# A change to a kernel

A Trainium2 kernel in Tile. Each change is traced through the code before it is run; then its result is given, and at the end why.

## The inputs

From the reference program:

~~~python
D_MODEL = 2048
BATCH = 1
SEQ = 256
DEPTH = 2
GRID_W = 64
CTX_LEN = 256
EXPAND = 2
D_INNER = EXPAND * D_MODEL
A_WIDTH = D_INNER // 2
H_A = 8
DV_A = A_WIDTH // H_A
DK_A = DV_A // 2
QK_WIDTH = H_A * DK_A
B_WIDTH = D_INNER - A_WIDTH
G_B = 8
GB_DIM = B_WIDTH // G_B
EVEN_IN = 2 * QK_WIDTH + 2 * A_WIDTH + 2 * B_WIDTH
C_WIDTH = D_INNER
ODD_IN = 4 * C_WIDTH
CONV_W = 3
CHUNK = 128
ROPE_BASE = 10000.0
EPS = 1e-6
N_EVEN = (DEPTH + 1) // 2
N_ODD = DEPTH // 2
kernel_name = "hybrid_retnet_fnet_shortconv_prefix_dit"
_drawn_inputs = setup_inputs
def setup_inputs(seed: int = 0) -> dict:
    key = jax.random.key(seed)
    ks = jax.random.split(key, 15)
    def nrm(k, shape, scale):
        return jax.random.normal(k, shape, jnp.float32) * scale
    base = jnp.asarray(np.log(-np.log1p(-2.0 ** (-5.0 - np.arange(H_A)))), jnp.float32)
    return {
        'x': nrm(ks[0], (BATCH, SEQ, D_MODEL), 1.0),
        'c': nrm(ks[1], (BATCH, D_MODEL), 1.0),
        'ctx': nrm(ks[2], (BATCH, CTX_LEN, D_MODEL), 1.0),
        'c_ctx': nrm(ks[3], (D_MODEL,), 1.0),
        'ada_w': nrm(ks[4], (DEPTH, D_MODEL, 3 * D_MODEL), 0.5 * D_MODEL ** -0.5),
        'ada_b': nrm(ks[5], (DEPTH, 3 * D_MODEL), 0.02),
        'norm_w': 1.0 + nrm(ks[6], (DEPTH, D_MODEL), 0.02),
        'ev_w_in': nrm(ks[7], (N_EVEN, D_MODEL, EVEN_IN), D_MODEL ** -0.5),
        'ret_decay_logit': base[None, None, :] + nrm(ks[8], (N_EVEN, 2, H_A), 0.1),
        'fno_w': nrm(ks[9], (N_EVEN, G_B, GB_DIM, GB_DIM), GB_DIM ** -0.5),
        'ev_w_out': nrm(ks[10], (N_EVEN, D_INNER, D_MODEL), D_INNER ** -0.5),
        'od_w_in': nrm(ks[11], (N_ODD, D_MODEL, ODD_IN), D_MODEL ** -0.5),
        'conv_w': nrm(ks[12], (N_ODD, CONV_W, C_WIDTH), CONV_W ** -0.5),
        'od_w_out': nrm(ks[13], (N_ODD, C_WIDTH, D_MODEL), C_WIDTH ** -0.5),
        'final_norm_w': 1.0 + nrm(ks[14], (D_MODEL,), 0.02),
    }
def setup_inputs(seed=0):
    import zlib
    import numpy as np
    out = dict(_drawn_inputs(seed))
    spreads = {}
    factors = {'norm_w': 4.967, 'final_norm_w': 2.785}
    for name, (base, spread) in spreads.items():
        noise = np.random.default_rng([zlib.crc32(name.encode()), seed]).standard_normal(out[name].shape)
        drawn = base * np.exp(spread * noise) if base else spread * noise
        out[name] = __import__('jax').numpy.asarray(drawn.astype(out[name].dtype))
    for name, factor in factors.items():
        out[name] = (out[name] * factor).astype(out[name].dtype)
    return out
~~~

## The kernel

This version passes the check below.

~~~python
from contextlib import ExitStack
import numpy as np
import concourse.bass as bass
from concourse import mybir
F32 = mybir.dt.float32
F32R = mybir.dt.float32r
AF = mybir.ActivationFunctionType
ALU = mybir.AluOpType
AX = mybir.AxisListType
D = 2048
T = 256
H = 8
DK = 128
P = 128
EPS = 1e-6
C_C, C_CC, C_AB0, C_NW0, C_ABG, C_NW1, C_FNW, C_LOG, C_CV, C_SEL = 0, 16, 32, 64, 80, 144, 160, 176, 192, 288
N_COLS = 290
K_D, K_CK, K_SK, K_CQ, K_SQ = 0, 512, 768, 1024, 1280
N_CST = 1536
def body(tc, a, out):
    nc = tc.nc
    es = ExitStack()
    with es:
        const = es.enter_context(tc.tile_pool(name="const", bufs=1))
        acts = es.enter_context(tc.tile_pool(name="acts", bufs=1))
        wp = es.enter_context(tc.tile_pool(name="wp", bufs=3))
        pp = es.enter_context(tc.tile_pool(name="pp", bufs=3, space=bass.MemoryType.PSUM))
        ap = es.enter_context(tc.tile_pool(name="ap", bufs=2, space=bass.MemoryType.PSUM))
        def psum(name):
            return pp.tile([P, 2, 512], F32, tag="ps", name=name)
        def bank(name):
            return ap.tile([P, 512], F32, tag="bk", name=name)
        def act_tile(tag, name):
            return acts.tile([P, 2, 512], F32R, tag=tag, name=name)
        def mm(o, l, r, start, stop):
            nc.tensor.matmul(o, l, r, start=start, stop=stop, skip_group_check=True)
        def sub(o, x, hi):
            nc.vector.tensor_tensor(o, x, hi.bitcast(F32), op=ALU.subtract)
        def mul(o, x, y):
            nc.vector.tensor_tensor(o, x, y, op=ALU.mult)
        def add(o, x, y):
            nc.vector.tensor_tensor(o, x, y, op=ALU.add)
        def dif(o, x, y):
            nc.vector.tensor_tensor(o, x, y, op=ALU.subtract)
        cols = const.tile([P, N_COLS], F32, name="cols")
        nc.sync.dma_start(cols[:], a["cols"])
        ones = const.tile([P, P], F32, name="ones")
        nc.vector.memset(ones[:], 1.0)
        eps = const.tile([P, 1], F32, name="eps")
        nc.vector.memset(eps[:], EPS)
        gv = const.tile([P, 64], F32, name="gv")
        mods = const.tile([P, 64], F32, name="mods")
        lg = const.tile([P, 48], F32, name="lg")
        sc32 = const.tile([P, 16, 32], F32, name="sc32")
        def load_raw(src):
            raw = wp.tile([P, 2048], F32, tag="raw", name="raw")
            nc.sync.dma_start(raw[:], src)
            return raw
        def slot():
            return (wp.tile([P, 512], F32R, tag="whi", bufs=6, name="whi")[:],
                    wp.tile([P, 512], F32R, tag="wlo", bufs=6, name="wlo")[:])
        def cut(x, hi, lo):
            nc.scalar.copy(hi, x)
            sub(lo, x, hi)
        def split_w(raw, spare=None):
            parts = []
            for pc in range(4):
                w = tuple(t[:] for t in spare()) if spare and pc == 3 else slot()
                cut(raw[:, pc * 512:(pc + 1) * 512], *w)
                parts.append(w)
            return parts
        tasks, stages = [], []
        turn = [0]
        quiet = [False]
        often = [True]
        def bg():
            if quiet[0]:
                return
            turn[0] ^= 1
            if tasks and (turn[0] or often[0]):
                tasks.pop(0)()
        def hook():
            if stages:
                f = stages.pop(0)
                if f is not None:
                    f()
        LOW = "L0 H0 L1 H1 L2 H2 L3 H3".split()
        HIGH = "H0 L0 H1 L1 H2 L2 H3 L3".split()
        FOURS = "H0 H1 H2 H3 L0 L1 L2 L3".split()
        SETTLE, AFTER = (HIGH, FOURS), (HIGH, LOW)
        def group_t(wd, i0, nkt, streams, orders=(LOW, LOW)):
            ps = [psum("gT") for _ in streams]
            last = nkt * 8 - 1
            for kt in range(nkt):
                raw = load_raw(wd[i0 + kt])
                bg()
                for pc, (hi, lo) in enumerate(split_w(raw)):
                    todo = orders[kt + pc > 0]
                    seen = set()
                    for what, j in ((x[0], int(x[1])) for x in todo):
                        k2, m = j // 2, j % 2
                        kc, c0 = kt * 8 + pc * 2 + k2, j * 128
                        n = 512 if what == "H" else 256
                        w = (hi if what == "H" else lo)[:, c0:c0 + 128]
                        for t, st in zip(ps, streams):
                            mm(t[:, m, 0:n], w, st[kc // 2][:, kc % 2, 0:n], kc == 0 and j not in seen,
                               kc == last and j in seen)
                        seen.add(j)
                    if pc % 2:
                        hook()
            return ps
        def group_d(wd, i0, nkt, x):
            t = bank("gD")
            for kt in range(nkt):
                raw = load_raw(wd[i0 + kt])
                bg()
                for pc, (hi, lo) in enumerate(split_w(raw)):
                    for k2 in range(2):
                        kc = kt * 8 + pc * 2 + k2
                        xh, xl = x[kc // 2][:, kc % 2, 0:256], x[kc // 2][:, kc % 2, 256:512]
                        for m in range(2):
                            c0 = k2 * 256 + m * 128
                            o = t[:, m * 256:m * 256 + 256]
                            mm(o, hi[:, c0:c0 + 128], xh, kc == 0 and m == 0, False)
                            mm(o, hi[:, c0:c0 + 128], xl, False, False)
                            mm(o, lo[:, c0:c0 + 128], xh, False, kc == nkt * 8 - 1)
            return t
        def group_n(wd, i0, streams):
            ps = [psum("gN") for _ in streams]
            for kt in range(4):
                raw = load_raw(wd[i0 + kt])
                bg()
                for pc, (hi, lo) in enumerate(split_w(raw)):
                    kc = kt * 4 + pc
                    fst, lst = kc == 0, kc == 15
                    for t, st in zip(ps, streams):
                        x = st[kc // 2]
                        for m in range(2):
                            xh = x[:, kc % 2, m * 128:m * 128 + 128]
                            xl = x[:, kc % 2, 256 + m * 128:256 + m * 128 + 128]
                            mm(t[:, m, :], xh, hi, fst, False)
                            mm(t[:, m, :], xl, hi, False, False)
                            mm(t[:, m, :], xh, lo, False, lst)
                    if pc % 2:
                        hook()
            return ps
        def lr(pool, t, name="t2", bufs=5, ring=5):
            r = pool.tile([P, 2, 256], F32, tag="t2", bufs=ring, name="lr_r")
            nc.scalar.copy(r[:], t[:, :, 256:512])
            s = pool.tile([P, 2, 256], F32, tag=name, bufs=bufs, name=name)
            add(s[:], t[:, :, 0:256], r[:])
            return s
        def rstd_bc(pool, ps_sum, n):
            r = pool.tile([P, 256], F32, tag="rstd", bufs=2, name="rstd")
            nc.scalar.activation(r[:], ps_sum, AF.Sqrt, bias=eps[:], scale=1.0 / n)
            nc.vector.reciprocal(r[:], r[:])
            return r
        def modulate(pool, dst, x, col, shift, rs):
            t = pool.tile([P, 256], F32, tag="modt", bufs=3, name="modt")
            nc.vector.scalar_tensor_tensor(t[:], x, col, rs[:], op0=ALU.mult, op1=ALU.mult)
            nc.scalar.activation(dst[:, 0:256], t[:], AF.Identity, bias=shift)
            nc.vector.scalar_tensor_tensor(dst[:, 256:512], t[:], shift, dst[:, 0:256].bitcast(F32),
                                           op0=ALU.add, op1=ALU.subtract)
        def split_act(dst, y):
            nc.scalar.copy(dst[:, :, 0:256], y)
            sub(dst[:, :, 256:512], y, dst[:, :, 0:256])
        hx = [act_tile(f"hx{e}", f"hx{e}") for e in range(8)]
        hc = [act_tile(f"c{e}", f"hc{e}") for e in range(8)]
        r_es = ExitStack()
        rp = r_es.enter_context(tc.tile_pool(name="ret", bufs=1))
        xT = [acts.tile([P, 4, 256], F32, tag=f"a{q}", name=f"xT{q}") for q in range(4)]
        cT = [acts.tile([P, 4, 256], F32, tag=f"a{4 + q}", name=f"cT{q}") for q in range(4)]
        def load_x(tiles, src):
            for q in range(4):
                nc.sync.dma_start(tiles[q][:], src[:, q * 4:q * 4 + 4, :])
        def load_ada(e):
            got = []
            for kq in range(4):
                src = a["ada0"][e * 4 + kq]
                if kq % 2:
                    raw = (rp.tile([P, 2048], F32, tag="v", bufs=1, name="raw") if kq == 1
                           else wp.tile([P, 2048], F32, tag="scb", bufs=1, name="raw"))
                    nc.sync.dma_start(raw[:], src)
                else:
                    raw = load_raw(src)
                got.append(raw)
            return got
        def norm_sums(tiles, rs, ps):
            acc = rp.tile([P, 4, 256], F32, tag="m4", bufs=2, name="nacc")
            for q in range(4):
                if q == 0:
                    nc.scalar.square(acc[:], tiles[q][:])
                    continue
                sq = rp.tile([P, 4, 256], F32, tag="m4", bufs=2, name="sq4")
                nc.scalar.square(sq[:], tiles[q][:])
                add(acc[:], acc[:], sq[:])
            add(acc[:, 0:2, :], acc[:, 0:2, :], acc[:, 2:4, :])
            for k in range(2):
                mm(ps[:, 0:256], ones[:], acc[:, k, :], k == 0, k == 1)
            nc.scalar.activation(rs[:], ps[:, 0:256], AF.Sqrt, bias=eps[:], scale=1.0 / D)
            nc.vector.reciprocal(rs[:], rs[:])
        scol = const.tile([P, 32], F32, name="scol")
        nc.scalar.activation(scol[:], cols[:, C_C:C_C + 32], AF.Silu)
        nc.vector.tensor_copy(sc32[:, :, 0:16], scol[:, 0:16].unsqueeze(2).to_broadcast([P, 16, 16]))
        nc.vector.tensor_copy(sc32[:, :, 16:32], scol[:, 16:32].unsqueeze(2).to_broadcast([P, 16, 16]))
        nc.vector.tensor_scalar(cols[:, C_AB0:C_AB0 + 16], cols[:, C_AB0:C_AB0 + 16], 1.0, None, op0=ALU.add)
        rs_x = rp.tile([P, 256], F32, tag="rstd", bufs=2, name="rs_x")
        rs_c = rp.tile([P, 256], F32, tag="rstd", bufs=2, name="rs_c")
        load_x(xT, a["xT"])
        pk, pvx, pvc = psum("pk"), psum("pvx"), psum("pvc")
        norm_sums(xT, rs_x, pvx[:, 0, :])
        gp, pq = bank("gemv"), bank("pq")
        def gemv(raw, kq):
            for t in range(4):
                mm(gp[32 * t:32 * t + 32, :], sc32[:, kq * 4 + t, :], raw[:, t * 512:t * 512 + 512], kq == 0, kq == 3)
        def gather():
            gs = rp.tile([P, 512], F32, tag="cst", name="gs")
            nc.vector.tensor_copy(gs[:], gp[:])
            return gs
        def modulation(e, gs):
            for n in range(4):
                mm(gp[:, 2 * n:2 * n + 2], gs[:, n * 128:n * 128 + 128], cols[:, C_SEL:C_SEL + 2], True, True)
            md = rp.tile([P, 4, 2], F32, tag="md", bufs=2, name="md")
            add(md[:, 0:2, :], gp[:, 0:4].rearrange("p (n s) -> p n s", s=2),
                cols[:, C_AB0 + 2 * e:C_AB0 + 2 * e + 2].unsqueeze(2).to_broadcast([P, 2, 2]))
            add(md[:, 2:4, :], gp[:, 4:8].rearrange("p (n s) -> p n s", s=2),
                cols[:, C_AB0 + 16 + 2 * e:C_AB0 + 18 + 2 * e].unsqueeze(2).to_broadcast([P, 2, 2]))
            mul(md[:, 0:2, :], md[:, 0:2, :],
                cols[:, C_NW0 + 2 * e:C_NW0 + 2 * e + 2].unsqueeze(2).to_broadcast([P, 2, 2]))
            return md
        def mod_stream(e, md, s):
            dst, src, rs = ((hx, xT, rs_x), (hc, cT, rs_c))[s]
            for k2 in range(2):
                kc = 2 * e + k2
                modulate(rp, dst[e][:, k2, :], src[kc // 4][:, kc % 4, :], md[:, k2, s:s + 1],
                         md[:, 2 + k2, s:s + 1], rs)
        def main_k(e, k2, w):
            hi, lo = w
            kc = 2 * e + k2
            for x, blocks in ((hx[e], kq_x), (hc[e], k_c)):
                xh, xl = x[:, k2, 0:256], x[:, k2, 256:512]
                for c0, t, m in blocks:
                    o = t[:, m * 256:m * 256 + 256]
                    mm(o, hi[:, c0:c0 + 128], xh, kc == 0 and m == 0, False)
                    mm(o, hi[:, c0:c0 + 128], xl, False, False)
                    mm(o, lo[:, c0:c0 + 128], xh, False, kc == 15)
        def main_v(e, k2, w):
            hi, lo = w
            kc = 2 * e + k2
            for x, t in ((hx[e], pvx), (hc[e], pvc)):
                for m in range(2):
                    xh, xl = x[:, k2, m * 128:m * 128 + 128], x[:, k2, 256 + m * 128:256 + m * 128 + 128]
                    mm(t[:, m, :], xh, hi, kc == 0, False)
                    mm(t[:, m, :], xl, hi, False, False)
                    mm(t[:, m, :], xh, lo, False, kc == 15)
        kq_x = [(0, pk[:, 0, :], 0), (128, pk[:, 0, :], 1), (256, pq, 0), (384, pq, 1)]
        k_c = [(0, pk[:, 1, :], 0), (128, pk[:, 1, :], 1)]
        def prepare(e, raws):
            for kq in range(4):
                gemv(raws[kq], kq)
            return modulation(e, gather())
        def spare():
            return (rp.tile([P, 512], F32R, tag="sga", bufs=2, name="whi"),
                    rp.tile([P, 512], F32R, tag="ot", bufs=2, name="wlo"))
        mds = [prepare(0, load_ada(0))]
        mod_stream(0, mds[0], 0)
        wraw = load_raw(a["w0s"][0])
        load_x(cT, a["ctxT"])
        norm_sums(cT, rs_c, pvc[:, 0, :])
        mod_stream(0, mds[0], 1)
        mds.append(prepare(1, load_ada(1)))
        mod_stream(1, mds[1], 0)
        mod_stream(1, mds[1], 1)
        wn = split_w(wraw, spare)
        for e in range(8):
            w = wn
            more = e < 6
            if e < 7:
                wraw = load_raw(a["w0s"][e + 1])
            raws = load_ada(e + 2) if more else None
            main_k(e, 0, w[0])
            if more:
                gemv(raws[0], 0)
            main_v(e, 0, w[1])
            if e < 7:
                wn = split_w(wraw, spare)
            if more:
                gemv(raws[1], 1)
                gemv(raws[2], 2)
            main_k(e, 1, w[2])
            if more:
                gemv(raws[3], 3)
                gs = gather()
            main_v(e, 1, w[3])
            if more:
                md = modulation(e + 2, gs)
                mod_stream(e + 2, md, 0)
                mod_stream(e + 2, md, 1)
        cst = rp.tile([P, N_CST], F32, tag="cst", name="cst")
        nc.sync.dma_start(cst[:], a["cst"])
        scb = wp.tile([P, 2048], F32, tag="scb", bufs=1, name="scb")
        nc.sync.dma_start(scb[:], a["cb"])
        nc.scalar.activation(scb[:], scb[:], AF.Silu)
        def mk_task(j):
            def f():
                raw = load_raw(a["adaT"][j])
                nc.vector.tensor_tensor_reduce(out=raw[:], in0=raw[:], in1=scb[:], scale=1.0, scalar=0.0,
                                               op0=ALU.mult, op1=ALU.add, accum_out=gv[:, j:j + 1])
            return f
        tasks.extend(mk_task(j) for j in range(64))
        nc.scalar.activation(lg[:, 0:16], cols[:, C_LOG:C_LOG + 16], AF.Exp)
        nc.vector.tensor_scalar(lg[:, 16:32], lg[:, 0:16], 256.0 * -1.0, None, op0=ALU.mult)
        nc.vector.tensor_scalar(lg[:, 32:48], lg[:, 0:16], -1.0, None, op0=ALU.mult)
        tabD = cst[:, K_D:K_D + 512]
        def masks(h):
            m = rp.tile([P, 4, 256], F32, tag="m4", bufs=2, name="mask")
            t1 = rp.tile([P, 512], F32, tag="t2", bufs=5, name="mt")
            t2 = rp.tile([P, 512], F32, tag="t2", bufs=5, name="mt")
            mx = m[:, 0:2, :].rearrange("p a b -> p (a b)")
            mc = m[:, 2:4, :].rearrange("p a b -> p (a b)")
            nc.vector.tensor_scalar(t1[:], tabD, 0.0, lg[:, 32 + h:33 + h], op0=ALU.max, op1=ALU.mult)
            nc.vector.tensor_scalar(t2[:], tabD, 0.0, lg[:, 8 + h:9 + h], op0=ALU.min, op1=ALU.mult)
            add(t1[:], t1[:], t2[:])
            nc.scalar.activation(mx, t1[:], AF.Exp)
            nc.scalar.activation(t2[:], tabD, AF.Exp, scale=lg[:, 32 + h:33 + h], bias=lg[:, 16 + h:17 + h])
            nc.scalar.activation(mc, tabD, AF.Exp, scale=lg[:, 8 + h:9 + h], bias=lg[:, 24 + h:25 + h])
            add(mc, mc, t2[:])
            return m
        def rope(t, tag, cc, ss):
            sw = rp.tile([P, 2, 256], F32, tag="t2", bufs=5, name="sw")
            nc.scalar.copy(sw[0:64, :, :], t[64:128, :, :])
            nc.scalar.copy(sw[64:128, :, :], t[0:64, :, :])
            o = rp.tile([P, 2, 256], F32, tag=tag, bufs=1, name=tag)
            mul(o[:], t, cst[:, cc:cc + 256].unsqueeze(1).to_broadcast([P, 2, 256]))
            mul(sw[:], sw[:], cst[:, ss:ss + 256].unsqueeze(1).to_broadcast([P, 2, 256]))
            add(o[:], o[:], sw[:])
            return o
        def retention(hh, m, q, k, kc, v):
            got = {}
            def scores():
                for j2, src in enumerate((k, kc)):
                    S = bank("S")
                    for jc in range(2):
                        mm(S[:, jc * 256:jc * 256 + 256], src[:, hh, jc * 128:jc * 128 + 128], q[:, hh, :], True, True)
                    mx = m[:, 2 * j2:2 * j2 + 2, :].rearrange("p a b -> p (a b)")
                    mul(mx, S[:], mx)
            def values():
                o = got["o"] = bank("o")
                vv = v()
                for e in range(2):
                    for jc in range(4):
                        mm(o[:, e * 256:e * 256 + 256], vv[:, jc, hh * 256 + e * 128:hh * 256 + e * 128 + 128],
                           m[:, jc, :], jc == 0, jc == 3)
                sq = got["sq"] = rp.tile([P, 2, 256], F32, tag="t2", bufs=5, name="sq")
                nc.scalar.square(sq[:], o[:].rearrange("p (e t) -> p e t", e=2))
                add(sq[:, 0, :], sq[:, 0, :], sq[:, 1, :])
            def norm():
                ps = bank("ss")
                mm(ps[:, 0:256], ones[:], got["sq"][:, 0, :], True, True)
                rs = rstd_bc(rp, ps[:, 0:256], 256)
                t = got["t"] = rp.tile([P, 2, 256], F32, tag="ot", bufs=2, name="ot")
                mul(t[:], got["o"][:].rearrange("p (e t) -> p e t", e=2), rs[:].unsqueeze(1).to_broadcast([P, 2, 256]))
            return scores, values, norm, got
        def silu_lr(pool, t, tag, nb=2):
            s = lr(pool, t)
            g = pool.tile([P, 2, 256], F32, tag=tag, bufs=nb, name=tag)
            nc.scalar.activation(g[:], s[:], AF.Silu)
            return g
        hf = [None] * 8
        HF = ["a6", "a7"] + [f"c{e}" for e in range(2, 8)]
        YA = [f"a{e}" for e in range(6)] + ["c0", "c1"]
        def fold_x(pool, e):
            nb = 5 if pool is rp else 4
            s = pool.tile([P, 2, 256], F32, tag="t2", bufs=nb, name="hs")
            add(s[:], hx[e][:, :, 0:256].bitcast(F32), hx[e][:, :, 256:512].bitcast(F32))
            eo = pool.tile([P, 2, 256], F32, tag="t2", bufs=nb, name="eo")
            add(eo[:, :, 1:128], s[:, :, 1:128], s[:, :, 255:128:-1])
            dif(eo[:, :, 129:256], s[:, :, 1:128], s[:, :, 255:128:-1])
            add(eo[:, :, 0:1], s[:, :, 0:1], s[:, :, 128:129])
            dif(eo[:, :, 128:129], s[:, :, 0:1], s[:, :, 128:129])
            hf[e] = act_tile(HF[e], f"hf{e}")
            split_act(hf[e], eo[:])
        w0 = a["w0"]
        iw = [0]
        yA = [None] * 8
        for pr in range(4):
            mk = [masks(2 * pr), masks(2 * pr + 1)]
            vbox = []
            def keys():
                tk, tkc = group_t(w0, iw[0], 2, [hx, hc])
                iw[0] += 2
                return rope(lr(rp, tk)[:], "k", K_CK, K_SK), lr(rp, tkc, "kc", 1)
            def queries():
                tq, = group_t(w0, iw[0], 2, [hx])
                iw[0] += 2
                return rope(lr(rp, tq)[:], "q", K_CQ, K_SQ)
            def values():
                pv = group_n(w0, iw[0], [hx, hc])
                iw[0] += 4
                return pv
            def keep(pv):
                v = rp.tile([P, 4, 512], F32, tag="v", bufs=1, name="v")
                vbox.append(v)
                nc.scalar.copy(v[:, 0:2, :], pv[0][:])
                nc.scalar.copy(v[:, 2:4, :], pv[1][:])
            def heads():
                return [retention(hh, mk[hh], q, k, kc, lambda: vbox[0]) for hh in range(2)]
            if pr == 0:
                kc = rp.tile([P, 2, 256], F32, tag="kc", bufs=1, name="kc")
                nc.scalar.copy(kc[:], pk[:, 1, :].rearrange("p (m t) -> p m t", m=2))
                k = rope(pk[:, 0, :].rearrange("p (m t) -> p m t", m=2), "k", K_CK, K_SK)
                q = rope(pq[:].rearrange("p (m t) -> p m t", m=2), "q", K_CQ, K_SQ)
                h0, h1 = heads()
                stages += [None, h0[0], h1[0], h0[1], h0[2], h1[1], None, h1[2]]
                keep((pvx, pvc))
            elif pr < 3:
                k, kc = keys()
                q = queries()
                h0, h1 = heads()
                stages += [None, h0[0], None, h1[0], None, None, None, None]
                stages += [None, h0[1], None, h0[2], None, h1[1], None, h1[2]]
                keep(values())
            else:
                k, kc = keys()
                stages += [None, lambda: fold_x(rp, 0), None, None, None, lambda: fold_x(rp, 1), None, None]
                keep(values())
                stages += [None, lambda: fold_x(rp, 2), None, lambda: fold_x(rp, 3)]
                quiet[0] = True
                q = queries()
                h0, h1 = heads()
                stages += [h0[0], None, h0[1], h1[0], h0[2], None, h1[1], None]
            sga = []
            for hh in range(2):
                tg, = group_t(w0, iw[0], 2, [hx])
                iw[0] += 2
                sga.append(silu_lr(rp, tg, "sga"))
            if pr == 3:
                h1[2]()
            for hh, hd in enumerate((h0, h1)):
                y = yA[2 * pr + hh] = act_tile(YA[2 * pr + hh], f"yA{2 * pr + hh}")
                t = hd[3]["t"]
                mul(t[:], t[:], sga[hh][:])
                split_act(y, t[:])
        r_es.close()
        f_es = ExitStack()
        fp = f_es.enter_context(tc.tile_pool(name="fou", bufs=1))
        def table(src, n, name):
            tr = fp.tile([P, 512], F32, tag="t2", bufs=4, name="tr")
            nc.sync.dma_start(tr[:, 0:n], src)
            hi = fp.tile([P, n], F32R, name=name + "h")
            lo = fp.tile([P, n], F32R, name=name + "l")
            nc.scalar.copy(hi[:], tr[:, 0:n])
            sub(lo[:], tr[:, 0:n], hi[:])
            return hi, lo
        tab = {}
        def setup_tables():
            th, tl = table(a["dft"][:, 0:512], 512, "t")
            nt = fp.tile([P, 256], F32R, name="nt")
            ntr = fp.tile([P, 512], F32, tag="t2", bufs=4, name="ntr")
            nc.sync.dma_start(ntr[:, 0:256], a["dft"][:, 512:768])
            nc.scalar.copy(nt[:], ntr[:, 0:256])
            ch, cl = table(a["dftc"], 512, "c")
            tab.update(th=th, tl=tl, nt=nt, ch=ch, cl=cl)
        def setup_middle():
            wm = fp.tile([P, 16, 2, 8], F32, tag="t2", bufs=4, name="wm")
            nc.sync.dma_start(wm[:], a["w0m"])
            dm = fp.tile([P, 16, 8], F32, name="dm")
            dif(dm[:], wm[:, :, 0, :], wm[:, :, 1, :])
            dmh = fp.tile([P, 16, 8], F32R, name="dmh")
            dml = fp.tile([P, 16, 8], F32R, name="dml")
            nc.scalar.copy(dmh[:], dm[:])
            sub(dml[:], dm[:], dmh[:])
            tab.update(dm=dm, dmh=dmh, dml=dml)
        e0 = fp.tile([P, 32], F32, name="e0")
        nc.vector.memset(e0[:], 0.0)
        nc.vector.memset(e0[:, 0:1], 1.0)
        rest = fp.tile([P, 1], F32, name="rest")
        nc.vector.memset(rest[:], 1.0)
        nc.vector.memset(rest[0:1, :], 0.0)
        sd = fp.tile([P, 16, 32], F32R, name="sd")
        zero = fp.tile([P, 512], F32, tag="t2", bufs=4, name="zero")
        nc.vector.memset(zero[:], 0.0)
        nc.vector.tensor_copy(sd[:], zero[:].rearrange("p (k c) -> p k c", k=16))
        def ends(e):
            nc.vector.tensor_copy(sd[:, 2 * e:2 * e + 2, 0:1], hf[e][:, :, 128:129].bitcast(F32))
            nc.vector.tensor_copy(sd[:, 2 * e:2 * e + 2, 1:2], hf[e][:, :, 384:385].bitcast(F32))
        for e in range(4):
            ends(e)
        umf = fp.tile([P, 16], F32, name="umf")
        nc.vector.memset(umf[:], 0.0)
        umh = fp.tile([P, 16], F32R, name="umh")
        uml = fp.tile([P, 16], F32R, name="uml")
        zero4 = fp.tile([P, 4], F32, name="zero4")
        nc.vector.memset(zero4[:], 0.0)
        ys = yA + [None] * 8
        def mm3(o, x, y, start, stop):
            mm(o, x[0], y[0], start, False)
            mm(o, x[1], y[0], False, False)
            mm(o, x[0], y[1], False, stop)
        def middle():
            dm, dmh, dml = tab["dm"], tab["dmh"], tab["dml"]
            pm = bank("pm")
            for kc in range(16):
                x = hf[kc // 2]
                mm3(pm[:, 0:8], (x[:, kc % 2, 0:128], x[:, kc % 2, 256:384]), (dmh[:, kc, :], dml[:, kc, :]),
                    kc == 0, kc == 15)
            dx = fp.tile([P, 16, 1], F32, name="dx")
            add(dx[:], sd[:, :, 0:1].bitcast(F32), sd[:, :, 1:2].bitcast(F32))
            pr = fp.tile([P, 16, 8], F32, tag="t2", bufs=4, name="pr")
            mul(pr[:], dm[:], dx[:].to_broadcast([P, 16, 8]))
            cr = fp.tile([P, 8], F32, name="cr")
            nc.vector.tensor_reduce(cr[:], pr[:].rearrange("p k g -> p g k"), axis=AX.X, op=ALU.add)
            mm(pm[0:32, 8:16], e0[:], cr[:], True, True)
            nc.scalar.copy(umf[:, 0:8], pm[:, 0:8])
            nc.scalar.copy(umf[0:32, 8:16], pm[0:32, 8:16])
            nc.scalar.copy(umh[:], umf[:])
            sub(uml[:], umf[:], umh[:])
        class half:
            def __init__(self, hf):
                self.hf, self.pu = hf, None
            def fold(self, kc):
                if kc % 2 == 0:
                    self.raw = load_raw(a["w0u"][self.hf * 8 + kc // 2])
                r = self.raw[:].rearrange("p (k s c) -> p k s c", k=2, s=2)[:, kc % 2, :, :]
                self.w = []
                for op in (add, dif):
                    x = fp.tile([P, 512], F32, tag="ef", bufs=2, name="ef")
                    op(x[:], r[:, 0, :], r[:, 1, :])
                    self.w.append(slot())
                    cut(x[:], *self.w[-1])
            def step(self, kc):
                if self.pu is None:
                    self.pu, self.pd = psum("pu"), bank("pd")
                    self.fold(0)
                k2, w = kc % 2, self.w
                x = hf[kc // 2]
                for s in range(2):
                    c0 = s * 128
                    mm3(self.pu[:, s, :], (x[:, k2, c0:c0 + 128], x[:, k2, 256 + c0:384 + c0]), w[s], kc == 0, kc == 15)
                mm(self.pd[0:32, :], sd[:, kc, :], w[0][0], kc == 0, False)
                mm(self.pd[0:32, :], sd[:, kc, :], w[0][1], False, kc == 15)
                if kc < 15:
                    self.fold(kc + 1)
                else:
                    self.finish()
            def finish(self):
                ds = fp.tile([P, 512], F32, tag="t2", bufs=4, name="ds")
                nc.scalar.copy(ds[0:32, :], self.pd[0:32, :])
                mm(self.pd[0:32, :], e0[0:32, :], ds[0:32, :], True, True)
                h = self.h = fp.tile([P, 2, 512], F32R, tag="uh", name="uh")
                l = self.l = fp.tile([P, 2, 512], F32R, tag="ul", name="ul")
                p = self.pu
                cut(p[:, 0, :], h[:, 0, :], l[:, 0, :])
                nc.scalar.activation(h[:, 1, :], p[:, 1, :], AF.Copy, scale=rest[:])
                nc.vector.scalar_tensor_tensor(l[:, 1, :], p[:, 1, :], rest[:], h[:, 1, :].bitcast(F32),
                                               op0=ALU.mult, op1=ALU.subtract)
                for t in (h, l):
                    t0 = t[:, 1, :].rearrange("p (g c) -> p g c", g=4)[:, :, 0:1]
                    nc.vector.tensor_copy(t0, zero4[:].unsqueeze(2))
                cut(self.pd[0:1, :], h[0:1, 1, :], l[0:1, 1, :])
        def fourier(g, u):
            got = {}
            j = (g % 4) * 128
            def split_bank(ps, name):
                hi = fp.tile([P, 2, 256], F32R, tag=name + "h", name=name + "h")
                lo = fp.tile([P, 2, 256], F32R, tag=name + "l", name=name + "l")
                p2 = ps[:].rearrange("p (a c) -> p a c", a=2)
                nc.scalar.copy(hi[:], p2)
                sub(lo[:], p2, hi[:])
                return hi, lo
            def load():
                wr = got["wr"] = fp.tile([P, 512], F32, tag="wr", bufs=1, name="wr")
                nc.sync.dma_start(wr[:], a["fno"][g].rearrange("p a c -> p (a c)"))
            def tables():
                wgh, wgl = slot()
                cut(got["wr"][:], wgh, wgl)
                ch, cl = tab["ch"], tab["cl"]
                pz = bank("pz")
                for r in range(2):
                    for c2 in range(2):
                        c0 = c2 * 256 + r * 128
                        mm3(pz[:, r * 256:r * 256 + 256], (ch[:, c0:c0 + 128], cl[:, c0:c0 + 128]),
                            (wgh[:, c2 * 256:c2 * 256 + 256], wgl[:, c2 * 256:c2 * 256 + 256]), c2 == 0, c2 == 1)
                got["z"] = split_bank(pz, "z")
            def tokens():
                mh, ml, kh, kl = umh[:, g:g + 1], uml[:, g:g + 1], umh[:, 8 + g:9 + g], uml[:, 8 + g:9 + g]
                eh, el = u.h[:, 0, j:j + 128], u.l[:, 0, j:j + 128]
                oh, ol = u.h[:, 1, j:j + 128], u.l[:, 1, j:j + 128]
                th, tl, nt = tab["th"], tab["tl"], tab["nt"]
                pP = bank("pP")
                po = pP[:, 0:256]
                mm3(po, (eh, el), (th[:, 0:256], tl[:, 0:256]), True, False)
                mm(po, oh, nt[:], False, False)
                mm(po, ol, nt[:], False, True)
                po, p0 = pP[:, 256:512], pP[0:1, 256:512]
                mm3(po, (oh, ol), (th[:, 256:512], tl[:, 256:512]), True, False)
                mm3(p0, (mh, ml), (th[:, 0:256], tl[:, 0:256]), False, False)
                mm(p0, kh, nt[:], False, False)
                mm(p0, kl, nt[:], False, True)
                got["p"] = split_bank(pP, "p")
            def product():
                (zh, zl), (ph, pl) = got["z"], got["p"]
                py = got["y"] = bank("py")
                for d in range(2):
                    for r in range(2):
                        mm3(py[:, d * 256:d * 256 + 256], [t[:, r, d * 128:d * 128 + 128] for t in (zh, zl)],
                            (ph[:, r, :], pl[:, r, :]), r == 0, r == 1)
            def gate():
                y = fp.tile([P, 2, 256], F32, tag="t2", bufs=4, name="yf")
                mul(y[:], got["y"][:].rearrange("p (d t) -> p d t", d=2), sgb[g][:])
                ys[8 + g] = act_tile(f"hx{g}", f"yB{g}")
                split_act(ys[8 + g], y[:])
            return load, tables, tokens, product, gate
        sgb = [None] * 8
        def gate_of(g):
            tg, = group_t(a["w0g"], 2 * g, 2, [hx if g < 4 else hf])
            s = lr(fp, tg, bufs=4, ring=4)
            sgb[g] = fp.tile([P, 2, 256], F32, tag="sgb", bufs=4, name="sgb")
            if g < 4:
                nc.scalar.activation(sgb[g][:], s[:], AF.Silu)
                return
            n = fp.tile([P, 2, 256], F32, tag="t2", bufs=4, name="un")
            add(n[:, :, 0:128], s[:, :, 0:128], s[:, :, 128:256])
            dif(n[:, :, 128:129], s[:, :, 0:1], s[:, :, 128:129])
            dif(n[:, :, 129:256], s[:, :, 127:0:-1], s[:, :, 255:128:-1])
            nc.scalar.activation(sgb[g][:], n[:], AF.Silu, scale=0.5)
        u0, u1 = half(0), half(1)
        gs = [fourier(g, u0 if g < 4 else u1) for g in range(8)]
        def both(*fs):
            def f():
                for x in fs:
                    x()
            return f
        def folds(kc):
            def f():
                if kc % 2 == 0 and kc < 8:
                    fold_x(fp, 4 + kc // 2)
                    ends(4 + kc // 2)
            return f
        def steps(*kcs):
            def f():
                for kc in kcs:
                    u0.step(kc)
                    folds(kc)()
            return f
        stages += [None, None, None, steps(0), steps(1), steps(2), steps(3, 4), steps(5), steps(6), steps(7, 8), steps(9),
                   steps(10), steps(11, 12), both(steps(13), setup_tables), both(steps(14), setup_middle), both(steps(15), gs[0][0])]
        for g in range(4):
            gate_of(g)
        stages += [both(lambda kc=kc: u1.step(kc), *((middle,) if kc == 0 else ()), gs[kc // 4][kc % 4 + 1],
                        *((gs[kc // 4 + 1][0],) if kc % 4 == 1 else ()))
                   for kc in range(16)]
        for g in range(4, 8):
            gate_of(g)
        g4, g5, g6, g7 = gs[4:]
        g4[1]()
        g5[0]()
        g4[2]()
        stages += [both(g4[3], g5[1], g6[0], g5[2]), both(g4[4], g5[3], g6[1], g7[0], g6[2]),
                   both(g5[4], g6[3], g7[1], g7[2]), both(g6[4], g7[3]), g7[4]]
        quiet[0] = often[0] = False
        t_out, = group_t(a["w0o"], 0, 4, [ys])
        f_es.close()
        def finish_mods(first, last):
            while len(tasks) > 64 - last:
                tasks.pop(0)()
            add(mods[:, first:last], gv[:, first:last], cols[:, C_ABG + first:C_ABG + last])
        finish_mods(0, 16)
        l1 = es.enter_context(tc.tile_pool(name="l1", bufs=1))
        x1 = [l1.tile([P, 2, 256], F32, name=f"x1_{b}") for b in range(8)]
        def project(wd, xs, gcol, xin, acc, first=None, post=None):
            def res(b, m, v, src):
                nc.vector.scalar_tensor_tensor(x1[b][:, m, :], v, mods[:, gcol + 2 * b + m:gcol + 2 * b + m + 1],
                                               src[:, m, :], op0=ALU.mult, op1=ALU.add)
            tot = None
            for b in range(8):
                src = xin(b)
                quiet[0] = b >= 7 - (post is not None)
                if b < 7:
                    t = first if b == 0 and first is not None else group_t(wd, 4 * b, 4, [xs], *({1: (SETTLE,), 2: (AFTER,)}.get(b, ())))[0]
                    s = lr(l1, t)
                    for m in range(2):
                        res(b, m, s[:, m, :], src)
                    if b == 0:
                        nc.scalar.square(acc[:], x1[b][:])
                    else:
                        sq = l1.tile([P, 2, 256], F32, tag="t2", bufs=5, name="sq")
                        nc.scalar.square(sq[:], x1[b][:])
                        add(acc[:], acc[:], sq[:])
                    for m in range(2 if post is not None else 0):
                        nc.scalar.activation(x1[b][:, m, :], x1[b][:, m, :], AF.Copy,
                                             scale=cols[:, post + 2 * b + m:post + 2 * b + m + 1])
                else:
                    t = group_d(wd, 4 * b, 4, xs)
                    tot = bank("tot")
                    for m in range(2):
                        mm(tot[:, 0:256], ones[:], acc[:, m, :], m == 0, False)
                    warm = l1.tile([P, 1], F32, tag="warm", name="warm")
                    nc.scalar.activation(warm[:], acc[:, 0, 0:1], AF.Sqrt)
                    sq = l1.tile([P, 2, 256], F32, tag="t2", bufs=5, name="sq")
                    for m in range(2):
                        res(b, m, t[:, m * 256:m * 256 + 256], src)
                        nc.scalar.square(sq[:, m, :], x1[b][:, m, :])
                        mm(tot[:, 0:256], ones[:], sq[:, m, :], False, m == 1)
            return rstd_bc(l1, tot[:, 0:256], D)
        def reload(b):
            xr = l1.tile([P, 2, 256], F32, tag="t2", bufs=5, name="xr")
            nc.sync.dma_start(xr[:], a["xT"][:, 2 * b:2 * b + 2, :])
            return xr
        acc0 = l1.tile([P, 2, 256], F32, tag="acc", name="acc0")
        rs1 = project(a["w0o"], ys, 0, reload, acc0, t_out)
        finish_mods(16, 48)
        nc.vector.scalar_tensor_tensor(mods[:, 16:32], mods[:, 16:32], 1.0, cols[:, C_NW1:C_NW1 + 16],
                                       op0=ALU.add, op1=ALU.mult)
        h1 = [act_tile(HF[e], f"h1_{e}") for e in range(8)]
        for kc in range(16):
            modulate(l1, h1[kc // 2][:, kc % 2, :], x1[kc // 2][:, kc % 2, :], mods[:, 16 + kc:17 + kc],
                     mods[:, 32 + kc:33 + kc], rs1)
        w1 = a["w1"]
        y1 = []
        for b in range(16):
            tcg, = group_t(w1, b * 8, 2, [h1], *((SETTLE,) if b in (1, 2) else ()))
            scg = lr(l1, tcg, "scg", 2)
            txt, = group_t(w1, b * 8 + 2, 2, [h1], *((AFTER,) if b in (1, 2) else ()))
            z = lr(l1, txt, "z", 2)
            mul(z[:], z[:], scg[:])
            cv = l1.tile([P, 2, 256], F32, tag="cv", bufs=2, name="cv")
            for m in range(2):
                w = [cols[:, C_CV + j * 32 + 2 * b + m:C_CV + j * 32 + 2 * b + m + 1] for j in range(3)]
                z4 = z[:, m, :].rearrange("p (r w) -> p r w", w=64)
                c4 = cv[:, m, :].rearrange("p (r w) -> p r w", w=64)
                nc.vector.tensor_scalar(cv[:, m, :], z[:, m, :], w[1], None, op0=ALU.mult)
                nc.vector.scalar_tensor_tensor(c4[:, :, 1:64], z4[:, :, 0:63], w[0], c4[:, :, 1:64],
                                               op0=ALU.mult, op1=ALU.add)
                nc.vector.scalar_tensor_tensor(c4[:, :, 0:63], z4[:, :, 1:64], w[2], c4[:, :, 0:63],
                                               op0=ALU.mult, op1=ALU.add)
            tbg, = group_t(w1, b * 8 + 4, 2, [h1])
            sbg = lr(l1, tbg)
            mul(cv[:], cv[:], sbg[:])
            tg, = group_t(w1, b * 8 + 6, 2, [h1])
            sg = silu_lr(l1, tg, "t2", 5)
            mul(cv[:], cv[:], sg[:])
            y1.append(act_tile(YA[b] if b < 8 else f"hx{b - 8}", f"y1_{b}"))
            split_act(y1[b], cv[:])
            quiet[0] = False
        finish_mods(48, 64)
        acc1 = l1.tile([P, 2, 256], F32, tag="acc", name="acc1")
        rs2 = project(a["w1o"], y1, 48, lambda b: x1[b], acc1, post=C_FNW)
        for b in range(8):
            o = l1.tile([P, 2, 256], F32, tag="t2", bufs=5, name="fo")
            if b < 7:
                mul(o[:], x1[b][:], rs2[:].unsqueeze(1).to_broadcast([P, 2, 256]))
            else:
                for m in range(2):
                    nc.vector.scalar_tensor_tensor(o[:, m, :], x1[b][:, m, :], cols[:, C_FNW + 14 + m:C_FNW + 15 + m],
                                                   rs2[:], op0=ALU.mult, op1=ALU.mult)
            nc.sync.dma_start(out[:, 2 * b:2 * b + 2, :], o[:])
def _tile_t(w):
    k = w.shape[0] // 1024
    return w.reshape(k, 8, P, 256).transpose(0, 2, 1, 3).reshape(k, P, 2048)
def _tile_n(w):
    return w.reshape(4, 4, P, 512).transpose(0, 2, 1, 3).reshape(4, P, 2048)
def _col(v):
    return v.reshape(-1, P).T
def _layout(i):
    f = {n: np.asarray(v) for n, v in i.items()}
    ada, w0, w1 = f["ada_w"], f["ev_w_in"][0], f["od_w_in"][0]
    ab = f["ada_b"]
    a = {}
    a["xT"] = f["x"][0].T.reshape(16, P, T).transpose(1, 0, 2)
    a["ctxT"] = f["ctx"][0].T.reshape(16, P, T).transpose(1, 0, 2)
    conv = np.concatenate([_col(f["conv_w"][0, j]) for j in range(3)], axis=1)
    sel = np.zeros((P, 2), np.float32)
    sel[0::32, 0] = 1.0
    sel[16::32, 1] = 1.0
    a["cols"] = np.concatenate([
        _col(f["c"][0]), _col(f["c_ctx"]), _col(ab[0, D:2 * D]), _col(ab[0, 0:D]), _col(f["norm_w"][0]),
        _col(ab[0, 2 * D:]), _col(ab[1, D:2 * D]), _col(ab[1, 0:D]), _col(ab[1, 2 * D:]),
        _col(f["norm_w"][1]), _col(f["final_norm_w"]),
        np.broadcast_to(f["ret_decay_logit"][0].reshape(1, 16), (P, 16)), conv, sel], axis=1)
    a["cb"] = np.broadcast_to(f["c"][0][None, :], (P, D))
    s = np.stack([ada[0][:, D:2 * D], ada[0][:, 0:D]])
    s = s.reshape(2, 4, 4, P, 8, 256).transpose(4, 1, 3, 2, 0, 5)
    a["ada0"] = s.reshape(32, P, 2048)
    g = np.concatenate([ada[0][:, 2 * D:].T, ada[1][:, D:2 * D].T, ada[1][:, 0:D].T, ada[1][:, 2 * D:].T])
    a["adaT"] = g.reshape(64, P, D)
    qo, ko, vo, gao, uo, gbo = 0, 1024, 2048, 4096, 6144, 8192
    st = np.concatenate([w0[:, ko:ko + 256], w0[:, qo:qo + 256], w0[:, vo:vo + 512]], axis=1)
    a["w0s"] = st.reshape(8, 2, P, 1024).transpose(0, 2, 1, 3).reshape(8, P, 2048)
    ts = []
    for pr in range(4):
        if pr:
            ts.append(_tile_t(w0[:, ko + 256 * pr:ko + 256 * pr + 256]))
            qv = [_tile_t(w0[:, qo + 256 * pr:qo + 256 * pr + 256]),
                  _tile_n(w0[:, vo + 512 * pr:vo + 512 * pr + 512])]
            ts.extend(qv if pr < 3 else qv[::-1])
        for hh in range(2):
            o = gao + 512 * pr + 256 * hh
            ts.append(_tile_t(w0[:, o:o + 256]))
    a["w0"] = np.concatenate(ts)
    wu = w0[:, uo:uo + 2048].reshape(2048, 8, 256)
    m = np.concatenate([[128], np.arange(255, 128, -1)])
    wu = np.stack([wu[:, :, 0:128], wu[:, :, m]], axis=1)
    a["w0m"] = wu[:, :, :, 0].reshape(16, P, 2, 8).transpose(1, 0, 2, 3)
    wu = wu.reshape(8, 2, P, 2, 2, 4, P).transpose(4, 0, 2, 1, 3, 5, 6)
    a["w0u"] = wu.reshape(16, P, 2048)
    a["w0g"] = np.concatenate([_tile_t(w0[:, gbo + 256 * g:gbo + 256 * g + 256]) for g in range(8)])
    a["w0o"] = np.concatenate([_tile_t(f["ev_w_out"][0][:, 256 * b:256 * b + 256]) for b in range(8)])
    ts = []
    for b in range(16):
        for part in (1, 2, 0, 3):
            ts.append(_tile_t(w1[:, part * 4096 + 256 * b:part * 4096 + 256 * b + 256]))
    a["w1"] = np.concatenate(ts)
    a["w1o"] = np.concatenate([_tile_t(f["od_w_out"][0][:, 256 * b:256 * b + 256]) for b in range(8)])
    a["fno"] = f["fno_w"][0].reshape(8, 2, P, 256).transpose(0, 2, 1, 3)
    j = np.arange(256).reshape(2, P)
    dd = (np.arange(256)[None, None, :] - j[:, :, None]).astype(np.float32)
    pos = np.arange(T)
    inv = np.float32(10000.0) ** (-np.arange(32, dtype=np.float32) / np.float32(32))
    ang = np.concatenate([(pos // 64).astype(np.float32)[:, None] * inv[None],
                          (pos % 64).astype(np.float32)[:, None] * inv[None]], axis=1).astype(np.float32)
    cs, sn = np.cos(ang).T.astype(np.float32), np.sin(ang).T.astype(np.float32)
    ck = np.concatenate([cs, cs])
    sk = np.concatenate([-sn, sn])
    ks = np.float32(DK ** -0.5)
    a["cst"] = np.concatenate([dd.transpose(1, 0, 2).reshape(P, 512), ck, sk, ck * ks, sk * ks], axis=1)
    l = np.arange(256)
    th = 2 * np.pi * ((l[:, None] * l[None, :]) % 256) / 256
    cs, sn = np.cos(th) / 16, np.sin(th) / 16
    even, odd = (l % 2 == 0) / 16.0, (l % 2) / 16.0
    ct, cc = cs[0:P].copy(), cs[:, 0:P].copy()
    ct[0], cc[:, 0] = even, even
    nt = np.zeros((P, 256))
    nt[0] = odd
    a["dft"] = np.concatenate([ct, sn[0:P], nt], axis=1)
    chan = np.concatenate([cc, odd[:, None], -sn[:, 1:P]], axis=1)
    a["dftc"] = chan.reshape(2, P, 256).transpose(1, 0, 2).reshape(P, 512)
    return {n: np.ascontiguousarray(v, dtype=np.float32) for n, v in a.items()}
def kernel(**inputs):
    import concourse.bacc as bacc
    import concourse.tile as tile
    from concourse.bass_utils import run_bass_kernel_spmd
    arrays = _layout(inputs)
    nc = bacc.Bacc("TRN2", target_bir_lowering=False, num_devices=1)
    aps = {n: nc.dram_tensor(n, v.shape, F32, kind="ExternalInput").ap() for n, v in arrays.items()}
    out = nc.dram_tensor("out", (P, 16, T), F32, kind="ExternalOutput").ap()
    with tile.TileContext(nc, schedule_with_timeline_sim=True) as tc:
        body(tc, aps, out)
    r = run_bass_kernel_spmd(nc, [arrays], core_ids=[0])
    o = r.results[0]["out"]
    return np.ascontiguousarray(o.transpose(1, 0, 2).reshape(D, T).T)[None]
~~~

## The check

Each version is built for the chip and then run in the instruction-level simulator with its race detector on. The run must end, and the outputs must be finite and agree with the reference within bounds. A version can fail by a data race, a semaphore race, a deadlock, NaN or inf, wrong values, a read of memory that it has not written, or a refusal by the build. The simulator fills memory that was never written with NaN and refuses most reads of bytes that still belong to an earlier tile. Tile gives a tile its slot at its first write; tiles of one tag take their slots in the order in which the code first writes them, while other ready work may be reordered; a deadlock over slots is found when the kernel is built.

## Change 1, to the kernel above

~~~diff
--- before.py
+++ after.py
@@ -435,6 +435,11 @@
                 iw[0] += 2
                 sga.append(silu_lr(rp, tg, "sga"))
             if pr == 3:
+                raw = load_raw(a["w0u"][0])[:].rearrange("p (k s c) -> p k s c", k=2, s=2)
+                first_u = wp.tile([P, 2, 2, 512], F32, tag="scb", bufs=1, name="first_u")
+                for k2 in range(2):
+                    for i, op in enumerate((add, dif)):
+                        op(first_u[:, k2, i, :], raw[:, k2, 0, :], raw[:, k2, 1, :])
                 h1[2]()
             for hh, hd in enumerate((h0, h1)):
                 y = yA[2 * pr + hh] = act_tile(YA[2 * pr + hh], f"yA{2 * pr + hh}")
@@ -472,26 +477,25 @@
             sub(dml[:], dm[:], dmh[:])
             tab.update(dm=dm, dmh=dmh, dml=dml)
         e0 = fp.tile([P, 32], F32, name="e0")
-        nc.vector.memset(e0[:], 0.0)
-        nc.vector.memset(e0[:, 0:1], 1.0)
+        nc.gpsimd.memset(e0[:], 0.0)
+        nc.gpsimd.memset(e0[:, 0:1], 1.0)
         rest = fp.tile([P, 1], F32, name="rest")
-        nc.vector.memset(rest[:], 1.0)
-        nc.vector.memset(rest[0:1, :], 0.0)
+        nc.gpsimd.memset(rest[:], 1.0)
+        nc.gpsimd.memset(rest[0:1, :], 0.0)
         sd = fp.tile([P, 16, 32], F32R, name="sd")
         zero = fp.tile([P, 512], F32, tag="t2", bufs=4, name="zero")
-        nc.vector.memset(zero[:], 0.0)
-        nc.vector.tensor_copy(sd[:], zero[:].rearrange("p (k c) -> p k c", k=16))
+        nc.gpsimd.memset(zero[:], 0.0)
+        nc.scalar.copy(sd[:], zero[:].rearrange("p (k c) -> p k c", k=16))
         def ends(e):
-            nc.vector.tensor_copy(sd[:, 2 * e:2 * e + 2, 0:1], hf[e][:, :, 128:129].bitcast(F32))
-            nc.vector.tensor_copy(sd[:, 2 * e:2 * e + 2, 1:2], hf[e][:, :, 384:385].bitcast(F32))
+            nc.scalar.copy(sd[:, 2 * e:2 * e + 2, 0:2], hf[e][:, :, 128:512:256].bitcast(F32))
         for e in range(4):
             ends(e)
         umf = fp.tile([P, 16], F32, name="umf")
-        nc.vector.memset(umf[:], 0.0)
+        nc.gpsimd.memset(umf[:], 0.0)
         umh = fp.tile([P, 16], F32R, name="umh")
         uml = fp.tile([P, 16], F32R, name="uml")
         zero4 = fp.tile([P, 4], F32, name="zero4")
-        nc.vector.memset(zero4[:], 0.0)
+        nc.gpsimd.memset(zero4[:], 0.0)
         ys = yA + [None] * 8
         def mm3(o, x, y, start, stop):
             mm(o, x[0], y[0], start, False)
@@ -517,12 +521,17 @@
             sub(uml[:], umf[:], umh[:])
         class half:
             def __init__(self, hf):
-                self.hf, self.pu = hf, None
+                self.hf, self.pu, self.w = hf, None, None
             def fold(self, kc):
+                self.w = []
+                if self.hf == 0 and kc < 2:
+                    for i in range(2):
+                        self.w.append(slot())
+                        cut(first_u[:, kc, i, :], *self.w[-1])
+                    return
                 if kc % 2 == 0:
                     self.raw = load_raw(a["w0u"][self.hf * 8 + kc // 2])
                 r = self.raw[:].rearrange("p (k s c) -> p k s c", k=2, s=2)[:, kc % 2, :, :]
-                self.w = []
                 for op in (add, dif):
                     x = fp.tile([P, 512], F32, tag="ef", bufs=2, name="ef")
                     op(x[:], r[:, 0, :], r[:, 1, :])
@@ -531,7 +540,8 @@
             def step(self, kc):
                 if self.pu is None:
                     self.pu, self.pd = psum("pu"), bank("pd")
-                    self.fold(0)
+                    if self.w is None:
+                        self.fold(0)
                 k2, w = kc % 2, self.w
                 x = hf[kc // 2]
                 for s in range(2):
@@ -643,7 +653,7 @@
                     u0.step(kc)
                     folds(kc)()
             return f
-        stages += [None, None, None, steps(0), steps(1), steps(2), steps(3, 4), steps(5), steps(6), steps(7, 8), steps(9),
+        stages += [None, None, lambda: u0.fold(0), steps(0), steps(1), steps(2), steps(3, 4), steps(5), steps(6), steps(7, 8), steps(9),
                    steps(10), steps(11, 12), both(steps(13), setup_tables), both(steps(14), setup_middle), both(steps(15), gs[0][0])]
         for g in range(4):
             gate_of(g)
~~~

### Trace

1. Hunks in the diff's order.
 a. End of `pr == 3`: one extra `load_raw(a["w0u"][0])` (tag `raw`, 3 slots), a new tile `first_u` [P,2,2,512] F32 (8192 bytes per partition) in pool `wp` under tag `scb`, `bufs=1`, and four VectorE add/subtract writes into it.
 b. Setup of `e0`, `rest`, `zero`, `umf`, `zero4`: memsets move from VectorE to GpSimd. The `sd` fill and `ends` move to ScalarE, and `ends` becomes one strided copy.
 c. `half.fold`: `self.w` starts as None. For `hf == 0` and `kc < 2` it cuts from `first_u` into `whi`/`wlo` slots and returns.
 d. `half.step`: calls `fold(0)` only if `self.w is None`.
 e. `stages`: the third None becomes `lambda: u0.fold(0)`.

2. Hunk a, operand shapes. The raw tile is [P,2048], viewed as k=2, s=2, c=512, so `raw[:, k2, 0, :]` is [P,512], and so is `first_u[:, k2, i, :]`. Both inputs and the output are F32 in SBUF over 128 partitions, and both inputs start at partition 0. The tile is 2*2*512*4 = 8192 bytes, the same as `scb` at 2048*4, so the tag does not grow. The operands are legal.

3. Hunk a, the slot. Tag `scb` has one slot. Its earlier holders are the `load_ada` tiles with `kq == 3`, which `gemv` finishes reading in the prologue. Next comes `scb = wp.tile([P, 2048], F32, tag="scb", bufs=1, name="scb")`, filled with `a["cb"]` and passed through Silu. `first_u` can receive the slot only after `scb` is released, and a release depends on all accessors of the tile. Question: is the last reader of `scb` traced before `first_u` is written?

4. Readers of `scb`. `mk_task` holds `tensor_tensor_reduce(out=raw[:], in0=raw[:], in1=scb[:], ...)`, and `tasks.extend(mk_task(j) for j in range(64))` queues 64 of them. Each runs when `bg()` or `finish_mods` pops it. While `often[0]` is True, every unquieted `bg()` pops one task, whatever `turn` is.
 - `pr == 0`: two gate groups of 2 loads, 4 pops.
 - `pr == 1`: keys 2, queries 2, values 4, gates 4, which is 12, total 16.
 - `pr == 2`: 12 again, total 28.
 - `pr == 3`: keys 2 and values 4, total 34; then `quiet[0] = True` precedes `queries()`, so queries and gates pop none.
 At `first_u`, 34 tasks are traced and 64 - 34 = 30 remain.

5. Where the other 30 are traced. `quiet[0]` stays True through all of the Fourier part until `quiet[0] = often[0] = False` just before `t_out, = group_t(a["w0o"], 0, 4, [ys])`. So task 34 and later ones are traced inside `group_t` for `w0o`, in `project` and in the `w1` groups. Each reads `scb`, so the release of `scb` waits for reads traced long after `first_u`.

6. Could these 30 reads be scheduled ahead of `first_u`? Tile may reorder ready work, so this has to be closed. Each task first does `raw = load_raw(a["adaT"][j])`, the first write of a tile of tag `raw`, and tiles of one tag are first written in code order. The raws between are the 16 of `w0g`, the later `w0u` tiles and the first `w0o` tile. Only three slots exist, so those must be released in turn, which needs their `split_w` cuts or folds.

7. Are those cuts free to run? The hook at stage index 2 runs in `gate_of(0)`, kt=1, pc=1, and calls `u0.fold(0)`. It does `self.w.append(slot())` and `cut(first_u[:, kc, i, :], *self.w[-1])`. The ScalarE copy is the first write of that `whi` tile and reads `first_u`, so it cannot run before `first_u` is written. Every later `whi` tile, beginning with `gate_of(1)`, kt=0, must be first written after it, since `whi` is one tag. Hence the raws of `gate_of(1)` and beyond are never cut, their slots are not freed, and the task's raw is never loaded.

8. The cycle therefore closes: `first_u`'s write waits for the release of `scb`; that release waits for task 34's reduce; that reduce waits for its raw load; that load waits for earlier raws to be freed; those wait for `whi` tiles behind `fold(0)`; `fold(0)` waits for `first_u`. No link depends on timing. `whi` has 6 slots, but extra slots would not alter the first-write order. The `first_u` raw also keeps one of three `raw` slots throughout.

9. Hunk b, operands. GpSimd memsets write SBUF tiles only (`e0`, `rest`, `zero`, `umf`, `zero4` come from `fp`, not PSUM), so the Trainium skill's ban on GpSimd touching PSUM is not met. `rest[0:1, :]` after `rest[:]`, and `e0[:, 0:1]` after `e0[:]`, overlap on the same engine; partitions stay with the same Q7 core, and Tile tracks the write-after-write too.

10. Hunk b, `ends`. `hf[e][:, :, 128:512:256]` selects columns 128 and 384, giving [P,2,2], against `sd[:, 2*e:2*e+2, 0:2]`, also [P,2,2]. Column 128 goes to `sd` column 0 and 384 to column 1, matching the removed pair of copies. The output is F32R as in `cut`. `sd` is filled from `zero` first, so columns 2 to 31 are written. This closes.

11. Hunks c to e, values. `fold(0)` gives the sum at i=0 and the difference at i=1, from k2=0; `fold(1)` does so from k2=1. `fold(2)` takes `kc % 2 == 0` and loads `w0u[1]`, as before. `u1` has `hf == 1` and `w is None`, so it folds itself at its first step. `step(0)` at stage 3 finds `self.w` set and skips the second fold. At stage 2 the four `whi` tiles of kt=1 plus two from `fold(0)` make 6, exactly the tag's count, and pc 0 and 1 have their matmuls earlier in code, so `fold(1)` can follow. The arithmetic is sound; only the slot of `first_u` is not.

12. Weighing. The one fault is the reuse of the single `scb` slot while 30 tasks still have to read `scb`. It binds on every schedule, and a deadlock over slots is found when the kernel is built, before any value is computed. No illegal operand or shape was found that would stop tracing earlier. The forecast is a deadlock at build.

Verdict before the run: it deadlocks (chance of passing: 3 in 100).

### Result

The version deadlocked.

~~~text
DeadlockException: Deadlock detected!
Tile first_u_4209 (needed by I-4210, InstTensorTensor from kernel.py::42) is waiting for a slot of tag 'scb' of pool 'wp' (bufs=1); all of that tag's slots are held by scb_1185.
Tile raw_4501 (needed by I-4502, InstDMACopy from kernel.py::57) is waiting for a slot of tag 'raw' (without tag= or offset=, a tile's tag is its name) of pool 'wp' (bufs=3); all of that tag's slots are held by raw_4207, raw_4398, raw_4440.
Tile wr_5300 (needed by I-5301, InstDMACopy from kernel.py::583) is waiting for a slot of tag 'wr' (without tag= or offset=, a tile's tag is its name) of pool 'fou' (bufs=1); all of that tag's slots are held by wr_5084.
Tile ef_4478 (needed by I-4479, InstTensorTensor from kernel.py::42) is waiting for a slot of tag 'ef' (without tag= or offset=, a tile's tag is its name) of pool 'fou' (bufs=2); all of that tag's slots are held by ef_4442, ef_4448.
If the tiles on a line above must be live at the same time, raise bufs= for their tag or give some of them another tag.
  line 857, in kernel: with tile.TileContext(nc, schedule_with_timeline_sim=True) as tc:
~~~

## Trying a fix

Steps 3 to 8 found this fault. The message's `first_u_4209` waits for the one slot of tag `scb` of pool `wp`, held by `scb_1185`; `raw_4501` and `ef_4478` wait behind that. A separate home is needed, and tags `c6` and `c7` lie idle between `hc` and `hf`.

~~~diff
--- before.py
+++ after.py
@@ -437,8 +437,8 @@
             if pr == 3:
                 raw = load_raw(a["w0u"][0])[:].rearrange("p (k s c) -> p k s c", k=2, s=2)
-                first_u = wp.tile([P, 2, 2, 512], F32, tag="scb", bufs=1, name="first_u")
+                first_u = [acts.tile([P, 2, 512], F32, tag=f"c{6 + k2}", name=f"first_u{k2}") for k2 in range(2)]
                 for k2 in range(2):
                     for i, op in enumerate((add, dif)):
-                        op(first_u[:, k2, i, :], raw[:, k2, 0, :], raw[:, k2, 1, :])
+                        op(first_u[k2][:, i, :], raw[:, k2, 0, :], raw[:, k2, 1, :])
                 h1[2]()
             for hh, hd in enumerate((h0, h1)):
@@ -528,5 +528,5 @@
                     for i in range(2):
                         self.w.append(slot())
-                        cut(first_u[:, kc, i, :], *self.w[-1])
+                        cut(first_u[kc][:, i, :], *self.w[-1])
                     return
                 if kc % 2 == 0:
~~~

The last readers of `hc[6]` and `hc[7]` are the matmuls of `values()` in `pr == 3`, traced before `first_u`. Its own last reads are `fold(0)` and `fold(1)` at stages 2 and 3; `hf[6]` and `hf[7]` come only after `step(4)` and `step(6)`. Each half is 4096 bytes, the size of its tag, so no space is added. The remaining risk is a fault hidden behind the deadlock; steps 10 and 11 speak against one. Chance of passing: 92 in 100.

The patched version passed the check.

The run confirms that the graph over the slots now closes without a deadlock and that the values agree; the patched version was not run on a chip. The patch cures the fault and keeps the whole change, with no extra space. It gives up only some freedom: the first writes of `hf[6]` and `hf[7]` now also wait for the cuts of `first_u`. By the code, tags `c4` and `c5` should also do, since `folds(0)` comes after `fold(1)`; that was not run. The memset and `ends` hunks were not run alone.

## Why change 1 failed

A tile under a one-slot tag waits for every accessor of the present holder, those traced after its own first write included. The rule comes from how Tile releases a slot. Before the change nothing was written under tag `scb` after the tile `scb`, so its readers in `tasks` could be traced as late as `project` and the `w1` groups without holding up any other tile.

On a chip. The build stops while the instructions are being ordered, so no program exists and nothing reaches a chip.

The trace in hindsight. Steps 4 to 8 decided it: 34 pops, 30 remaining readers of `scb`, and the cycle through `raw` and `whi`. False, step 7: "Every later `whi` tile, beginning with `gate_of(1)`, kt=0". The next ones belong to `fold(1)`, called by `steps(0)` at the pc=3 hook of `gate_of(0)`, kt=1; the cycle is unaffected. The doubts closed in steps 9 to 11 on memsets, the strided `ends` copy and the folds stand in lines that the patched version keeps, apart from how `fold` indexes `first_u`, and it passed.

To carry over. When a new tile must take a slot that an earlier tile holds, list every accessor of that holder, queued closures such as `tasks` included, and find those still untraced where the new tile is first written. It is a deadlock if one of them waits, by any path, for the new tile.
